# A change to a kernel

A Trainium2 kernel in raw Bass. Each change is traced through the code before it is run; then its result is given, and at the end why.

## The inputs

From the reference program:

~~~python
D_MODEL = 1024
BATCH = 1
SEQ = 512
DEPTH = 2
N_A_LAYERS = DEPTH // 2
N_B_LAYERS = DEPTH - N_A_LAYERS
CONV_WIDTH = 31
D_FF = 2816
FFN_CONV_WIDTH = 3
N_HEADS = 8
HEAD_DIM = 64
V_DIM = 2 * HEAD_DIM
Q_BLOCK = 128
EPS = 1e-6
NEG_INF = -1e30
kernel_name = "yoco_conformer_diffattn_convffn"
_drawn_inputs = setup_inputs
def setup_inputs(seed: int = 0) -> dict:
    key = jax.random.key(seed)
    ks = iter(jax.random.split(key, 40))
    def nrm(shape, scale):
        return jax.random.normal(next(ks), shape, jnp.float32) * scale
    def gain(shape):
        return 1.0 + 0.05 * jax.random.normal(next(ks), shape, jnp.float32)
    na, nbl, d = N_A_LAYERS, N_B_LAYERS, D_MODEL
    qk_width = N_HEADS * 2 * HEAD_DIM
    v_width = N_HEADS * V_DIM
    return {
        "x": nrm((BATCH, SEQ, d), 1.0),
        "conv_norm_g": gain((na, d)),
        "conv_pw1_w": nrm((na, d, 2 * d), d ** -0.5),
        "conv_pw1_b": nrm((na, 2 * d), 0.02),
        "conv_dw_w": nrm((na, CONV_WIDTH, d), CONV_WIDTH ** -0.5),
        "conv_dw_b": nrm((na, d), 0.02),
        "conv_ln_g": gain((na, d)),
        "conv_ln_b": nrm((na, d), 0.02),
        "conv_pw2_w": nrm((na, d, d), d ** -0.5),
        "conv_pw2_b": nrm((na, d), 0.02),
        "kv_norm_g": gain((d,)),
        "w_k": nrm((d, qk_width), d ** -0.5),
        "w_v": nrm((d, v_width), d ** -0.5),
        "k_norm_g": gain((HEAD_DIM,)),
        "attn_norm_g": gain((nbl, d)),
        "w_q": nrm((nbl, d, qk_width), d ** -0.5),
        "q_norm_g": gain((nbl, HEAD_DIM)),
        "lambda_q1": nrm((nbl, HEAD_DIM), 0.1),
        "lambda_k1": nrm((nbl, HEAD_DIM), 0.1),
        "lambda_q2": nrm((nbl, HEAD_DIM), 0.1),
        "lambda_k2": nrm((nbl, HEAD_DIM), 0.1),
        "subln_g": gain((nbl, V_DIM)),
        "w_o": nrm((nbl, v_width, d), v_width ** -0.5),
        "ffn_norm_g": gain((DEPTH, d)),
        "ffn_w_in": nrm((DEPTH, d, 2 * D_FF), d ** -0.5),
        "ffn_dw_w": nrm((DEPTH, FFN_CONV_WIDTH, 2 * D_FF), FFN_CONV_WIDTH ** -0.5),
        "ffn_dw_b": nrm((DEPTH, 2 * D_FF), 0.02),
        "ffn_w_out": nrm((DEPTH, D_FF, d), D_FF ** -0.5),
    }
def setup_inputs(seed=0):
    import zlib
    import numpy as np
    out = dict(_drawn_inputs(seed))
    spreads = {}
    factors = {'conv_ln_b': 2.674,
     'k_norm_g': 3.409,
     'attn_norm_g': 3.393,
     'q_norm_g': 2.799,
     'lambda_k1': 4.885,
     'lambda_q2': 5.458,
     'lambda_k2': 8.0,
     'ffn_dw_b': 2.812}
    for name, (base, spread) in spreads.items():
        noise = np.random.default_rng([zlib.crc32(name.encode()), seed]).standard_normal(out[name].shape)
        drawn = base * np.exp(spread * noise) if base else spread * noise
        out[name] = __import__('jax').numpy.asarray(drawn.astype(out[name].dtype))
    for name, factor in factors.items():
        out[name] = (out[name] * factor).astype(out[name].dtype)
    return out
~~~

## The kernel

This version passes the check below. Parts that the changes do not touch are left out, as marked.

~~~python
import math
from contextlib import ExitStack, contextmanager
import numpy as np
import concourse.bass as bass
from concourse import mybir
F32 = mybir.dt.float32
F32R = mybir.dt.float32r
BF16 = mybir.dt.bfloat16
ALU = mybir.AluOpType
ACT = mybir.ActivationFunctionType
AX_X = mybir.AxisListType.X
P = 128
D = 1024
SEQ = 512
KT = D // P
TB = SEQ // P
TAPS = 31
D_FF = 2816
FT = D_FF // P
FTAPS = 3
HEADS = 8
HD = 64
VD = 2 * HD
EPS = 1e-6
NEG = -1e30
LAM_INIT = 0.8 - 0.6 * math.exp(-0.3)
RING = 2
SLOT = KT * 2 * P
TILE0 = 2
GROUPS = HEADS // 2
CHUNKS = [KT, KT, FT - 2 * KT]
DVE_TILES = [0, 1, 2]
PE_TILES = [3, 4, 5, 6, 7]
PHASES = 4
CH = P // PHASES
OFFSETS = (TAPS + PHASES - 2) // PHASES + 1
BAND_COLS = OFFSETS * P
# ... lines 38 to 44 stand in the diff
SB_BANDS = 3
XG_BANDS = 7
BAND_AT = (PHASES - 1) * CH
Dblock = 3
HOMES = SB_BANDS + RAW_BANDS + XG_BANDS
AGAIN = [n for n in range(HOMES) if not SB_BANDS <= n < SB_BANDS + RAW_BANDS]
LN_ORDER = [0, 1, 2, 3, 4, 5, 6, 7]
LN_FIRST = 3
LN_EARLY = 6
PARAM_WIDTHS = [
    ("conv_norm_g", KT), ("pw1_b", 2 * KT), ("dw_w", KT * TAPS), ("dw_b", KT), ("ln_g", KT), ("ln_b", KT),
    ("pw2_b", KT), ("kv_norm_g", KT), ("attn_norm_g", KT), ("ffn_norm_g", 2 * KT), ("ffn_dw_w", 2 * 2 * FT * FTAPS),
    ("ffn_dw_b", 2 * 2 * FT), ("k_norm_g", 1), ("q_norm_g", 1), ("subln_g", 1),
]
PARAM_AT = {}
N_PARAMS = 0
for _name, _width in PARAM_WIDTHS:
    PARAM_AT[_name] = N_PARAMS
    N_PARAMS += _width
def unit_plan():
    first, widths = {}, []
    def phase(name, count, width=SLOT):
        first[name] = len(widths)
        widths.extend([width] * count)
    def ffn(layer):
        for c, tiles in enumerate(CHUNKS):
            phase(("in", layer, c), tiles)
            phase(("out", layer, c), KT // 2, tiles * 2 * P)
# ... lines 73 to 85 left out
SET_OF = {b: n for n, blocks in enumerate(SETS) for b in blocks}
# ... lines 87 to 97 left out
FILL = {q: [("part",) + divmod(n, PART) for n in (2 * q, 2 * q + 1)] for q in range(10)}
for n in range(4 * HELD):
    FILL.setdefault(10 + 10 * n // (4 * HELD), []).append(("held",) + divmod(n, HELD))
# ... lines 101 to 106 left out
def attention_schedule(dense, step):
    for i in range(LEAD + 24 * GROUPS):
        dense(*(divmod(i, 24) if i < 24 * GROUPS else (GROUPS, i - 24 * GROUPS)))
        if i >= LEAD:
            h, slot = divmod(i - LEAD, 12)
            for name in SLOTS[slot]:
                if name not in LATE:
                    step(h, name)
                elif h:
                    step(h - 1, name)
    for n, name in enumerate(LATE):
        dense(GROUPS, LEAD + n)
        step(HEADS - 1, name)
# ... lines 120 to 131 left out
        before = self.base + self.count
# ... lines 133 to 137 left out
def trunk(nc, x_t, stream, params, lambdas, out_t):
    with ExitStack() as ctx:
# ... lines 140 to 145 left out
        def put(name, at, shape, dtype=F32):
# ... lines 147 to 149 left out
        x, at = put("x", top, [P, KT, SEQ])
        xg_band, _ = put("xg_band", at, [P, XG_BANDS * BAND_COLS])
        xg_hi, at = put("xg_hi", at, [P, KT, SEQ], F32R)
        xg_lo, at = put("xg_lo", at, [P, KT, SEQ], F32R)
        w_raw, at = put("w_raw", at, [P, RING, SLOT])
        w_hi, at = put("w_hi", at, [P, RING, SLOT], F32R)
        w_lo, at = put("w_lo", at, [P, RING, SLOT], F32R)
        wo_hi = xg_hi.rearrange("p (j k) s -> p j (k s)", j=2)
        wo_lo = xg_lo.rearrange("p (j k) s -> p j (k s)", j=2)
        par, at = put("par", at, [P, N_PARAMS])
        ident, at = put("ident", at, [P, P])
        ones, at = put("ones", at, [P, P])
        ident16, at = put("ident16", at, [P, P], BF16)
        mask16, at = put("mask16", at, [P, P], BF16)
        small, at = put("small", at, [P, 128])
        conv_area = -(-at // HOME) * HOME
        at = conv_area
        act_hi, at = put("act_hi", at, [P, KT, SEQ], F32R)
        act_lo, area = put("act_lo", at, [P, KT, SEQ], F32R)
# ... lines 169 to 191 left out
        sq, at = put("sq", area, [P, 2, SEQ])
        sq_sum, at = put("sq_sum", at, [P, SEQ])
        rs, at = put("rs", at, [P, SEQ])
        ms, own_area = put("ms", at, [P, SEQ])
        UP = SEQ + FTAPS - 1
        ffn_u, at = put("ffn_u", own_area, [P, 4, UP])
        ffn_t, at = put("ffn_t", at, [P, 4, SEQ])
        CP = SEQ + TAPS - 1
        conv_u, at = put("conv_u", conv_area, [P, KT, CP])
        u2, at = put("u2", at, [P, BANDS, PHASE_COLS])
        assert at <= area
        conv_a, at = put("conv_a", own_area, [P, 2, SEQ])
        conv_b, at = put("conv_b", at, [P, SEQ])
        conv_c, at = put("conv_c", at, [P, KT, SEQ])
        ln_sq, at = put("ln_sq", at, [P, 2, SEQ])
        band_sb, at = put("band_sb", at, [P, max(SB_BANDS * BAND_COLS, Dblock * BAND)])
        dblock = band_sb[:, 0:Dblock * BAND].rearrange("p (n c) -> p n c", n=Dblock)
        taken, at = put("taken", at, [P, CH])
        neg_shift = conv_a[:, 0, :]
        sum_sq, at = put("sum_sq", at, [P, SEQ])
# ... lines 212 to 216 left out
        lam_in, at = put("lam_in", at, [P, 4, HD])
        lam_prod, at = put("lam_prod", at, [P, 2, HD])
        v_both, at = put("v_both", area, [P, 2, 2, TB, 2 * VD], F32R)
        v_hi, v_lo = v_both[:, 0], v_both[:, 1]
        k_sb, at = put("k_sb", at, [P, 2, TB, 2 * P])
        q_sb, at = put("q_sb", at, [P, 2, TB, 2 * P])
        kq_sq, at = put("kq_sq", at, [P, TB, 2 * P])
        kT_hi, at = put("kT_hi", at, [P, SEQ], F32R)
        kT_lo, at = put("kT_lo", at, [P, SEQ], F32R)
        qT_hi, at = put("qT_hi", at, [P, SEQ], F32R)
        qT_lo, at = put("qT_lo", at, [P, SEQ], F32R)
        dT_hi, at = put("dT_hi", at, [P, 10 * P], F32R)
        dT_lo, at = put("dT_lo", at, [P, 10 * P], F32R)
        prob, at = put("prob", at, [P, 2, 2, SEQ])
        o_sb, at = put("o_sb", at, [P, TB, VD])
        bank = [ctx.enter_context(nc.psum_tensor(f"bank{n}", [P, SEQ], F32)) for n in range(8)]
        CONV = (4, 5, 6)
# ... lines 234 to 237 left out
        band = nc.dram_tensor("band", (len(PE_TILES), P, BAND), F32, kind="Internal").ap()
        band_rows = nc.dram_tensor("band_rows", (BANDS * P, BAND_COLS), F32, kind="Internal").ap()
# ... lines 240 to 253 left out
        tiles = sem("tiles")
# ... lines 255 to 285 left out
        band_set = [sem(f"band_set{n}") for n in range(len(PE_TILES))]
        band_copied = [sem(f"band_copied{n}") for n in range(len(PE_TILES))]
        band_in = [sem(f"band_in{n}") for n in range(HOMES)]
        band_used = sem("band_used")
        band_out = sem("band_out")
        u_split = sem("u_split")
        last_split = sem("last_split")
# ... lines 293 to 298 left out
        rest_summed = sem("rest_summed")
# ... lines 300 to 343 left out
        def band_slot(n):
            return n if n < HOMES else AGAIN[(n - HOMES) % len(AGAIN)]
        def band_home(n):
            at = band_slot(n)
            if at < SB_BANDS:
                home = band_sb
            elif at < SB_BANDS + RAW_BANDS:
                home, at = w_raw.rearrange("p j c -> p (j c)"), at - SB_BANDS
            else:
                home, at = xg_band, at - SB_BANDS - RAW_BANDS
            return home[:, at * BAND_COLS:(at + 1) * BAND_COLS]
        def band_count(n):
            return 16 * sum(band_slot(i) == band_slot(n) for i in range(n + 1))
        def band_last(n):
            return max(i for i in range(n) if band_slot(i) == band_slot(n))
        block = ctx.enter_context(nc.Block())
        @block.sync
        def _(sp):
            sp.dma_start(par[:, 0:FIRST_PARAMS], params[:, 0:FIRST_PARAMS]).then_inc(par_in, 16)
            sp.dma_start(w_raw[:, 0, 0:SLOT // 2], stream[:, 0:SLOT // 2]).then_inc(w_first, 16)
            for k in range(KT):
                sp.dma_start(x[:, k, :], x_t[k * P:(k + 1) * P, :]).then_inc(x_in[k], 16)
                if k == 1:
                    sp.dma_start(w_raw[:, 0, SLOT // 2:SLOT], stream[:, SLOT // 2:SLOT]).then_inc(w_in[0], 16)
            sp.dma_start(w_raw[:, 1, :], stream[:, STARTS[1]:STARTS[2]]).then_inc(w_in[1], 16)
            sp.dma_start(par[:, FIRST_PARAMS:N_PARAMS], params[:, FIRST_PARAMS:N_PARAMS]).then_inc(par_rest, 16)
            sp.dma_start(lam_in, lambdas).then_inc(lam_in_sem, 16)
            def store_band(tile):
                sp.wait_ge(band_made, tile + 1)
# ... lines 373 to 379 stand in the diff
                    sp.dma_start(bass.AP(band_rows.tensor, (tile * PHASES * P + r * CH) * BAND_COLS,
                                         [[BAND_COLS, CH], [P * BAND_COLS, PHASES], [1, BAND_COLS]]),
                                 bass.AP(band.tensor, tile * P * BAND + r * CH, [[BAND, CH], [CH * BAND, PHASES], [1, BAND_COLS]])
                                 ).then_inc(band_copied[tile], 16)
            def load_unit(n):
                sp.wait_ge(w_lo_done, n - RING + 1)
                sp.dma_start(w_raw[:, n % RING, :], stream[:, STARTS[n]:STARTS[n + 1]]).then_inc(w_in[n % RING], 16)
            load_unit(2)
            load_unit(3)
            load_unit(4)
            store_band(0)
            store_band(1)
            copy_bands(0)
            load_unit(5)
            copy_bands(1)
            store_band(2)
            store_band(3)
            load_unit(6)
            store_band(4)
            copy_bands(2)
            load_unit(7)
# ... lines 401 to 408 stand in the diff
                    sp.wait_ge(tiles, TILE0 + 2 * KT)
# ... lines 410 to 417 stand in the diff
                if n == HOMES + SB_BANDS:
                    for j in range(RING):
                        sp.wait_ge(band_used, SB_BANDS + 2 + j)
                        sp.dma_start(w_raw[:, j, :], stream[:, STARTS[KT + j]:STARTS[KT + j + 1]]).then_inc(w_in[j], 16)
            n = KT + RING
            while n < UNITS:
                width = WIDTHS[n]
                count = 1
                while n + count < UNITS and WIDTHS[n + count] == width and n + count != FIRST["wo"]:
                    count += 1
                if n == FIRST["wo"]:
                    for u, pair in enumerate(WO_PAIRS):
                        sp.wait_ge(w_lo_done, n + u - RING + 1)
                        sp.dma_start(w_raw[:, u % RING, :], stream[:, STARTS[n + pair]:STARTS[n + pair + 1]]
                                     ).then_inc(w_in[u % RING], 16)
                    n += len(WO_PAIRS)
                    continue
                assert n % RING == 0 and count % RING == 0
                with sp.Fori(0, count // RING) as i:
                    for j in range(RING):
                        sp.wait_ge(w_lo_done, n + j - RING + 1 + RING * i)
                        sp.dma_start(w_raw[:, j, 0:width],
# ... lines 440 to 442 left out
            for k in range(KT):
                sp.wait_ge(x_new, 3 * KT + k + 1)
                sp.dma_start(out_t[k * P:(k + 1) * P, :], x[:, k, :]).then_inc(out_s, 16)
            sp.wait_ge(out_s, 16 * KT)
        @block.gpsimd
        def _(pool):
# ... lines 449 to 462 left out
            pool.memset(dblock[:, :, BAND_AT + TAPS * CH:BAND], 0.0).then_inc(band_edges, 1)
# ... lines 464 to 476 left out
            for g in range(PHASES):
                for r in range(PHASES):
                    at = conv_u[g * CH:(g + 1) * CH, KT - 1, r:CP:PHASES]
                    got = pool.tensor_copy(u2[r * CH:(r + 1) * CH, BANDS - PHASES + g, 0:at.shape[-1]], at)
            got.then_inc(last_split, 1)
# ... lines 482 to 495 left out
            def step(h, name):
# ... lines 497 to 501 left out
            attention_schedule(dense, step)
        @block.scalar
        def _(act):
# ... lines 505 to 508 left out
            def split_weights(n, j):
                act.wait_ge(w_in[j], (n - j) * (16 // RING) + 16)
                act.wait_ge(tiles, TILE0 + 2 * n - 2)
                act.activation(w_hi[:, j, :], w_raw[:, j, :], ACT.Copy).then_inc(w_hi_done, 1)
            def split_gained(n, parts):
                j = n % RING
                if 0 in parts:
                    act.wait_ge(w_in[j], (n - j) * (16 // RING) + 16)
                    act.wait_ge(tiles, TILE0 + 2 * n - 2)
                for k in (2 * part + i for part in parts for i in range(2)):
                    cols = slice(k * 2 * P, (k + 1) * 2 * P)
                    got = act.activation(w_hi[:, j, cols], w_raw[:, j, cols], ACT.Copy, scale=p(row_gain[n], k))
                    if k % 2:
                        got.then_inc(w_hi_part, 1)
            def xg_tile(stage, k, square=True):
                scale = p(gains[stage][0], gains[stage][1] + k) if gains[stage] else 1.0
                act.activation(xg_hi[:, k, :], x[:, k, :], ACT.Copy, scale=scale).then_inc(xg_hi_done, 1)
# ... lines 526 to 537 left out
            act.activation(w_hi[:, 0, 0:SLOT // 2], w_raw[:, 0, 0:SLOT // 2], ACT.Copy).then_inc(w_first_hi, 1)
# ... lines 539 to 543 left out
            for k in range(KT):
                act.wait_ge(x_in[k], 16)
                xg_tile("conv", k, square=False)
                if k == 1:
                    act.wait_ge(w_in[0], 16)
                    act.activation(w_hi[:, 0, SLOT // 2:SLOT], w_raw[:, 0, SLOT // 2:SLOT], ACT.Copy).then_inc(w_hi_done, 1)
                for n in squares.get(k, ()):
                    first_square(n)
            split_weights(1, 1)
# ... lines 553 to 555 left out
            split_weights(2, 0)
            act.wait_ge(par_rest, 16)
            for m in range(KT):
                act.wait_ge(c_g, m + 1)
                act.activation(conv_a[:, 1, :], conv_a[:, 1, :], ACT.Sigmoid, bias=p("pw1_b", KT + m)).then_inc(c_sig, 1)
                if 0 < m < KT - 2:
                    split_weights(m + 2, m % RING)
                if m == KT - 1:
                    continue
                act.wait_ge(c_u, m + 1)
                if m in PE_TILES:
                    act.wait_ge(pad_done, 2)
                    n = PHASES * (m - PE_TILES[0])
                    for g in range(PHASES):
                        for r in range(PHASES):
                            at = conv_u[g * CH:(g + 1) * CH, m, r:CP:PHASES]
                            got = act.activation(u2[r * CH:(r + 1) * CH, n + g, 0:at.shape[-1]], at, ACT.Copy)
                    got.then_inc(u_split, 1)
                else:
                    act.activation(conv_c[:, m, :], conv_u[:, m, 0:SEQ], ACT.Identity, bias=p("dw_b", m),
                                   scale=p("dw_w", m * TAPS)).then_inc(c_tap, 1)
            def shifted_square(i):
                act.wait_ge(xs_done, i + 1)
# ... lines 579 to 596 stand in the diff
            act.wait_ge(var_done, 1)
            act.activation(ln_s, ln_v, ACT.Sqrt, bias=eps).then_inc(std_done, 1)
            fetch_table(ACT.Silu)
            for k in range(KT):
                act.wait_ge(y_n, k + 1)
                act.activation(conv_c[:, k, :], conv_c[:, k, :], ACT.Silu, bias=p("ln_b", k),
                               scale=p("ln_g", k)).then_inc(y_s, 1)
                act.wait_ge(y_s, k + 1)
                act.activation(act_hi[:, k, :], conv_c[:, k, :], ACT.Copy).then_inc(a_hi_done, 1)
            def residual_units(first, count, stage, ahead=1):
                for u in range(count):
                    n = first + u
                    split = n + ahead
                    if split in row_gain:
                        pass
                    elif split < UNITS and n != FIRST["pw2"]:
                        split_weights(split, split % RING)
                    if stage is not None:
                        for k in (2 * u, 2 * u + 1):
                            act.wait_ge(x_new, SQ[stage] - KT + k + 1)
                            xg_tile(stage, k)
                    if split == FIRST["kqv"]:
                        split_gained(split, range(4))
            residual_units(FIRST["pw2"], KT // 2, "ffn0")
            def split_rest(j):
                n = FIRST["in", 1, 0] + j
                act.wait_ge(tiles, TILE0 + 2 * n - 2)
                act.activation(w_hi[:, j, PART * 2 * P:SLOT], w_raw[:, j, PART * 2 * P:SLOT], ACT.Copy).then_inc(w_hi_done, 1)
            def projection_end():
                for k in range(KT):
                    act.wait_ge(x_new, SQ["ffn1"] - KT + k + 1)
                    if k == 0:
                        act.wait_ge(tiles, TILE0 + 2 * FIRST["wo"] + 2)
# ... lines 630 to 633 left out
            def ffn(layer, next_stage):
                for c, count in enumerate(CHUNKS):
# ... lines 636 to 638 left out
                    if c == 0:
                        if layer == 0:
                            split_weights(n0 + 1, 1)
                        mean_square(1 if layer == 0 else 3)
                    def unit(i, j):
# ... lines 644 to 653 left out
                        split_weights(n + 2, j)
                        act.wait_ge(prod_done, f + 1)
                        act.activation(act_hi[:, bass.ds(t - t0, 1), :], ffn_t[:, 2 * j + 1, :].rearrange("p (a b) -> p a b", a=1),
                                       ACT.Copy).then_inc(a_hi_done, 1)
# ... lines 658 to 664 left out
            def dense(g, q):
                if g == GROUPS:
                    if q == 0:
                        split_weights(FIRST["wo"] + 1, 1)
                    if q in (3, 4, 8, 9):
                        j, half = divmod((3, 4, 8, 9).index(q), 2)
                        n = FIRST["wo"] + RING + j
                        cols = slice(half * SLOT // 2, (half + 1) * SLOT // 2)
                        if half == 0:
                            act.wait_ge(w_in[j], (n - j) * (16 // RING) + 16)
                            act.wait_ge(tiles, TILE0 + 2 * FIRST["wo"])
                        got = act.activation(wo_hi[:, j, cols], w_raw[:, j, cols], ACT.Copy)
                        if half == 1:
                            got.then_inc(w_hi_done, 1)
                    if q in (14, 18):
# ... lines 680 to 683 left out
                        act.activation(w_hi[:, j, 0:PART * 2 * P], w_raw[:, j, 0:PART * 2 * P], ACT.Copy).then_inc(w_hi_first, 1)
                    return
                n = FIRST["kqv"] + 3 * g + q // 8
                if n + 1 == FIRST["wo"]:
                    if q % 8 == 0:
                        act.sem_inc(w_hi_done, 3 * GROUPS)
                        split_weights(n + 1, (n + 1) % RING)
# ... lines 691 to 695 left out
                u, part = divmod(q, 4)
# ... lines 697 to 699 left out
                if u < 2 and part % 2 == 1:
                    act.wait_ge(tiles, TILE0 + 2 * n + part // 2 + 1)
# ... lines 702 to 709 left out
                if u == 2 and part % 2 == 1:
                    act.wait_ge(tiles, TILE0 + 2 * n + part // 2 + 1)
                    for b in (part - 1, part):
                        got = act.activation(v_hi[:, g % 2, b, :], bank[2 * (n % RING) + part // 2][:, (b % 2) * 2 * P:(b % 2 + 1) * 2 * P],
                                             ACT.Copy, scale=rs_t[:, b:b + 1])
                    got.then_inc(v_hi_s, 1)
            def d_hi(h, n):
                act.wait_ge(dt_done, 3 * h + n + 1)
                for b in SETS[n]:
                    w = (b + 1) * P
                    got = act.activation(dT_hi[:, TRI[b]:TRI[b] + w], bank[6][:, COLUMN[b]:COLUMN[b] + w], ACT.Copy)
# ... lines 721 to 729 left out
            def step(h, name):
                if name == "turn K":
                    act.wait_ge(turned, 2 * h + 1)
                    act.activation(kT_hi[:, :], bank[7][:, :], ACT.Copy, scale=p("k_norm_g")).then_inc(turned_hi, 1)
                elif name == "turn Q":
                    act.wait_ge(turned, 2 * h + 2)
                    act.activation(qT_hi[:, :], bank[6][:, :], ACT.Copy, scale=gq8).then_inc(turned_hi, 1)
# ... lines 737 to 742 left out
                elif name == "turn output":
                    act.wait_ge(oT_done, h + 1)
                    act.activation(act_hi[:, h, :], bank[7][:, :], ACT.Copy, scale=gsub).then_inc(oT_h, 1)
# ... lines 746 to 749 left out
            attention_schedule(dense, step)
# ... lines 751 to 753 left out
        def _(dve):
            own = Own(dve, dve_own)
            sub = ALU.subtract
            def split_weights(n, j):
                dve.wait_ge(w_hi_done, n + 1)
                dve.tensor_tensor(w_lo[:, j, :], w_raw[:, j, :], w_hi[:, j, :].bitcast(F32), sub).then_inc(w_lo_done, 1)
# ... lines 760 to 774 left out
            own.mark(dve.memset(u2[:, :, PHASE_COLS - 1:PHASE_COLS], 0.0))
# ... lines 776 to 802 left out
            split_weights(1, 1)
# ... lines 804 to 812 left out
            def convolve(count):
                for n, t in taps[:count]:
                    m = DVE_TILES[n]
                    if t == TAPS:
# ... lines 817 to 819 left out
                        dve.tensor_tensor(conv_c[:, m, :], conv_c[:, m, :], conv_b, ALU.add).then_inc(c_done, 1)
                        continue
                    src = conv_u[:, m, t:t + SEQ]
# ... lines 823 to 834 left out
                    chain = conv_b if which else conv_c[:, m, :]
# ... lines 836 to 838 left out
            def make_band(tile):
# ... lines 840 to 843 left out
                dve.tensor_tensor(dblock[:, tile % Dblock, BAND_AT:BAND_AT + TAPS * CH].rearrange("p (t c) -> p t c", c=CH),
                                  p("dw_w", PE_TILES[tile] * TAPS, TAPS).rearrange("p (t c) -> p t c", c=1).broadcast_to([P, TAPS, CH]),
                                  taken.rearrange("p (t c) -> p t c", t=1).broadcast_to([P, TAPS, CH]),
                                  ALU.mult).then_inc(band_made, 1)
            for m in range(KT):
# ... lines 849 to 851 left out
                dve.wait_ge(tiles, TILE0 + 2 * m + 1)
# ... lines 853 to 855 left out
                dve.wait_ge(tiles, TILE0 + 2 * m + 2)
                dve.tensor_tensor(conv_a[:, 1, :], bank[2 * j + 1][:, :], rs, ALU.mult).then_inc(c_g, 1)
                if m == 0:
                    split_weights(2, 0)
                else:
                    convolve(2)
                own.wait(a)
                dve.wait_ge(c_sig, m + 1)
                dve.sem_inc(banks_free, 1)
                if m == 0:
                    dve.wait_ge(par_rest, 16)
                    dve.wait_ge(const_ready, 4)
                    dve.tensor_reduce(taken, ident.rearrange("p (b c) -> p c b", c=CH), AX_X, ALU.add).then_inc(taken_set, 1)
                dve.scalar_tensor_tensor(out=conv_u[:, m, TAPS - 1:CP], in0=conv_a[:, 0, :], scalar=p("pw1_b", m),
                                         in1=conv_a[:, 1, :], op0=ALU.add, op1=ALU.mult).then_inc(c_u, 1)
                for tile in {0: (0, 1), 1: (2, 3), 2: (4,)}.get(m, ()):
                    make_band(tile)
                convolve({0: 2, 1: 2, 2: 3}.get(m, 4))
                if 0 < m < KT - 2:
                    split_weights(m + 2, j)
            convolve(4)
            dve.wait_ge(lam_in_sem, 16)
            own.wait(own.mark(dve.tensor_tensor(lam_prod, lam_in[:, 0:2], lam_in[:, 2:4], ALU.mult)))
            dve.tensor_reduce(lam_sum, lam_prod, AX_X, ALU.add).then_inc(lam_summed, 1)
            own.mark(dve.tensor_scalar(gq8, p("q_norm_g"), HD ** -0.5, None, ALU.mult))
            own.mark(dve.tensor_scalar(gsub, p("subln_g"), 1.0 - LAM_INIT, None, ALU.mult))
            def shift(i):
                k = LN_ORDER[i]
# ... lines 884 to 892 stand in the diff
                    dve.wait_ge(c_done, k + 1)
                    got = dve.tensor_tensor(xs[:, i % 2, :], conv_c[:, k, :], neg_shift, ALU.add)
                got.then_inc(xs_done, 1)
            def add_rest(i):
                dve.wait_ge(xs_done, i + 1)
                other = sum_rest if i > LN_FIRST + 1 else xs[:, (i - 1) % 2, :]
                if i > LN_FIRST + 1:
                    dve.wait_ge(rest_summed, i - LN_FIRST - 1)
                dve.tensor_tensor(sum_rest, other, xs[:, i % 2, :], ALU.add).then_inc(rest_summed, 1)
            def take_square(i):
                dve.wait_ge(xs_sq, i + 1)
                if i > 1:
                    dve.wait_ge(sq_taken, i)
                dve.tensor_tensor(sum_sq, sum_sq if i > 1 else ln_sq[:, 0, :], ln_sq[:, i % 2, :],
                                  ALU.add).then_inc(sq_taken, 2 if i == 1 else 1)
            convolve(sum(n < LN_FIRST for n, t in taps))
            dve.wait_ge(c_done, LN_FIRST)
            own.wait(own.mark(dve.tensor_tensor(sum_first, conv_c[:, 0, :], conv_c[:, 1, :], ALU.add)))
            dve.tensor_tensor(sum_first, sum_first, conv_c[:, 2, :], ALU.add).then_inc(first_summed, 1)
            convolve(len(taps))
            split_weights(KT, 0)
            dve.wait_ge(shift_mm, 1)
# ... lines 915 to 935 stand in the diff
                    return own.mark(dve.tensor_tensor(conv_c[:, k, :], conv_c[:, k, :], neg_mean, ALU.add))
                return own.mark(dve.scalar_tensor_tensor(out=conv_c[:, k, :], in0=conv_c[:, k, :], scalar=p("dw_b", k), in1=neg_mean,
                                                         op0=ALU.add, op1=ALU.add))
            dve.wait_ge(rest_stat, 1)
            own.wait(own.mark(dve.tensor_scalar(ln_d, bank[REST][:, 0:TB], 1.0 / D, None, ALU.mult)))
            own.wait(own.mark(dve.tensor_tensor(ln_d2, ln_d, ln_d, ALU.mult)))
            dve.wait_ge(sq_stat, KT - LN_EARLY + 1)
            own.wait(own.mark(dve.scalar_tensor_tensor(out=ln_v, in0=bank[STAT][:, 0:TB], scalar=1.0 / D, in1=ln_d2,
                                                       op0=ALU.mult, op1=sub)))
            dve.tensor_scalar(ln_v, ln_v, 0.0, None, ALU.max).then_inc(var_done, 1)
            dve.wait_ge(std_done, 1)
            own.wait(own.mark(dve.reciprocal(ln_r, ln_s)))
            dve.tensor_tensor(ln_diag, ident[:, :].rearrange("p (b d) -> p b d", b=1).broadcast_to([P, TB, P]),
                              ln_r.rearrange("p (b d) -> p b d", d=1).broadcast_to([P, TB, P]), ALU.mult).then_inc(diag_done, 1)
            dve.wait_ge(delta_mm, 1)
            own.wait(own.mark(dve.scalar_tensor_tensor(out=neg_mean, in0=bank[DELTA][:, :], scalar=-1.0 / D, in1=neg_shift,
                                                       op0=ALU.mult, op1=ALU.add)))
            ahead = 3
            centred = [centre(k) for k in range(ahead)]
            dve.wait_ge(rstd_mm, 1)
            for k in range(KT + 1):
                if k < KT:
                    own.wait(centred[k])
                    dve.tensor_tensor(conv_c[:, k, :], conv_c[:, k, :], bank[RSTD][:, :], ALU.mult).then_inc(y_n, 1)
                if k + ahead < KT:
                    centred.append(centre(k + ahead))
                if k >= 1:
                    dve.wait_ge(a_hi_done, k)
                    dve.tensor_tensor(act_lo[:, k - 1, :], conv_c[:, k - 1, :], act_hi[:, k - 1, :].bitcast(F32),
                                      sub).then_inc(a_lo_done, 1)
            def residual_units(first, stage, bias=None):
                for u in range(KT // 2):
# ... lines 968 to 970 left out
                    elif n + 1 < UNITS and n != FIRST["pw2"]:
                        split_weights(n + 1, (n + 1) % RING)
                    for j in range(2):
                        k = 2 * u + j
                        dve.wait_ge(tiles, TILE0 + 2 * n + j + 1)
# ... lines 976 to 997 left out
            def projection_end():
                dve.wait_ge(part_added, 4)
                for k in range(KT):
                    dve.wait_ge(tiles, TILE0 + 2 * FIRST["wo"] + k + 1)
# ... lines 1002 to 1012 left out
            def ffn(layer, next_stage):
                own.wait(own.mark(dve.memset(ffn_u[:, :, 0:FTAPS - 1], 0.0)))
                if layer == 0:
                    split_weights(FIRST["in", layer, 0] + 1, 1)
                inverse_root(2 if layer == 0 else 4)
                for c, count in enumerate(CHUNKS):
# ... lines 1019 to 1021 left out
                    def unit(i, j, split=True):
                        n, f, t = n0 + j + 2 * i, f0 + j + 2 * i, t0 + j + 2 * i
                        for s in range(2):
                            dve.wait_ge(tiles, TILE0 + 2 * n + s + 1)
# ... lines 1026 to 1029 left out
                            if s == 0 and split:
                                split_weights(n + 1, 1 - j)
# ... lines 1032 to 1035 left out
                            own.wait(own.mark(dve.scalar_tensor_tensor(
                                out=v, in0=u[:, 1:1 + SEQ], scalar=p("ffn_dw_w", w + 1), in1=v,
                                op0=ALU.mult, op1=ALU.add)))
                            dve.scalar_tensor_tensor(out=v, in0=u[:, 0:SEQ], scalar=p("ffn_dw_w", w), in1=v,
# ... lines 1040 to 1056 left out
            def dense(g, q):
                if g == GROUPS:
                    if q == 2:
                        split_weights(FIRST["wo"] + 1, 1)
# ... lines 1061 to 1064 left out
                    if q in (6, 7, 11, 12):
                        j, half = divmod((6, 7, 11, 12).index(q), 2)
# ... lines 1067 to 1078 left out
                if n + 1 == FIRST["wo"]:
                    if q % 8 == 4:
                        split_weights(n + 1, (n + 1) % RING)
# ... lines 1082 to 1098 left out
                u, part = divmod(q, 4)
# ... lines 1100 to 1135 left out
            def differ(h, n):
# ... lines 1137 to 1142 left out
                rows = slice(lo, hi, hi - 1 - lo if hi - lo > 1 else 1)
                total = prob_sum.rearrange("p (b c) -> p b c", c=2)
                own.wait(own.mark(dve.reciprocal(inv[:, h % 2, rows, :], total[:, rows, :])))
                own.wait(own.mark(dve.scalar_tensor_tensor(out=ratio[:, rows], in0=inv[:, h % 2, rows, 1], scalar=neg_lam,
                                                           in1=total[:, rows, 0], op0=ALU.mult, op1=ALU.mult)))
# ... lines 1148 to 1152 left out
            def step(h, name):
# ... lines 1154 to 1191 left out
            attention_schedule(dense, step)
# ... lines 1193 to 1195 left out
        def _(pe):
            def weights(w, j, k, m):
                return w[:, j, (k * 2 + m) * P:(k * 2 + m + 1) * P]
            def passes(out, j, m, k, hi, lo, first, last, whi=w_hi, wlo=w_lo):
                for s, (w, v) in enumerate(((whi, hi), (whi, lo), (wlo, hi))):
                    got = pe.matmul(out, weights(w, j, k, m), v[:, k, :], start=(k == first and s == 0),
                                    stop=(k == last and s == 2), skip_group_check=True)
# ... lines 1203 to 1206 left out
            def unit(n, j, hi, lo, count, late=0, ready=None, between=None, at=None, begun=False, each=None):
# ... lines 1208 to 1217 left out
                for m, k in order:
# ... lines 1219 to 1221 left out
                    if k == count - 1:
                        got.then_inc(tiles, 1)
# ... lines 1224 to 1230 left out
            def square_add(k):
                pe.wait_ge(sq_done, SQ["ffn1"] + k + 1)
                pe.matmul(bank[NORM][:, :], ones[:, :], sq[:, k % 2, :], start=(k == 0), stop=(k == KT - 1),
                          skip_group_check=True).then_inc(norm_mm if k == KT - 1 else sq_added, 1)
            def xg_ready(stage):
                return lambda k: pe.wait_ge(xg_lo_done, XG[stage] + k + 1)
            pe.wait_ge(dve_const, 1)
            pe.wait_ge(const_ready, 4)
            pe.sem_inc(tiles, TILE0)
            for _ in range(WARM):
                pe.matmul(bank[0][:, 0:P], ident[:, :], ones[:, :], start=True, stop=True)
            def first_ready(k):
                if k == KT // 2:
                    begin(0)
                xg_ready("conv")(k)
            unit(0, 0, xg_hi, xg_lo, KT, 4, first_ready, begun=True)
            unit(1, 1, xg_hi, xg_lo, KT, between=lambda: square_sum(0), at=1)
            with pe.Fori(1, KT // 2) as i:
                for j in range(2):
                    unit(2 * i + j, j, xg_hi, xg_lo, KT)
            def square_stat(squares, first=False, last=False):
                for t in range(TB):
# ... lines 1253 to 1273 stand in the diff
            pe.wait_ge(sq_taken, LN_EARLY)
            square_stat(sum_sq, first=True)
            pe.wait_ge(xs_sq, KT - 1)
            square_stat(ln_sq[:, 0, :])
            pe.wait_ge(rest_summed, KT - LN_FIRST - 1)
            for t in range(TB):
                got = pe.matmul(bank[REST][:, t:t + 1], sum_rest[:, t * P:(t + 1) * P], ones[:, 0:1],
                                start=(t == 0), stop=True, skip_group_check=True)
            got.then_inc(rest_stat, 1)
            pe.wait_ge(xs_sq, KT)
# ... lines 1284 to 1290 stand in the diff
                unit(first + 1, 1, hi, lo, count)
                unit(first + 2, 0, hi, lo, count)
                unit(first + 3, 1, hi, lo, count)
            residual_units(FIRST["pw2"], act_hi, act_lo, KT, KT, lambda k: pe.wait_ge(a_lo_done, 2 + k + 1))
            def ffn(layer):
                hi, lo = xg_hi, xg_lo
                for c, count in enumerate(CHUNKS):
                    n0 = FIRST["in", layer, c]
                    i0 = 0
                    if c == 0:
                        if layer == 0:
                            unit(n0, 0, hi, lo, KT, 2, xg_ready("ffn0"), lambda: square_sum(1), KT - 3)
                        else:
                            unit(n0, 0, hi, lo, KT, 2, xg_ready("ffn1"), each=lambda k: k in SQUARE_AT and square_add(SQUARE_AT[k]))
                        unit(n0 + 1, 1, hi, lo, KT)
                        i0 = 1
                    with pe.Fori(i0, count // 2) as i:
                        for j in range(2):
                            unit(n0 + 2 * i + j, j, hi, lo, KT)
                    a0 = 2 + KT + layer * FT + sum(CHUNKS[:c])
                    residual_units(FIRST["out", layer, c], act_hi, act_lo, count, 2, lambda k: pe.wait_ge(a_lo_done, a0 + k + 1))
            ffn(0)
            def dense(g, q):
                if g == GROUPS:
                    for kind, tile, k in FILL.get(q, []):
# ... lines 1316 to 1333 left out
                u, b = divmod(at // 2, 4)
# ... lines 1335 to 1339 left out
                for k in range(at % 2 * 4, at % 2 * 4 + 4):
                    if g == 0 and at < 2:
                        xg_ready("kqv")(k)
                    for s, (v, w) in enumerate(((xg_hi, w_hi), (xg_hi, w_lo), (xg_lo, w_hi))):
                        got = pe.matmul(out, v[:, k, b * P:(b + 1) * P], w[:, j, k * 2 * P:(k + 1) * 2 * P],
                                        start=(k == 0 and s == 0 and (g, at) != (0, 2)), stop=(k == KT - 1 and s == 2),
                                        skip_group_check=True)
                if q % 4 == 3:
                    got.then_inc(tiles, 1)
                if g == 0 and q == 2:
                    pe.wait_ge(sq_added, 2 + 3 * KT)
                    for t in range(TB):
                        last = pe.matmul(bank[NORM][:, t:t + 1], sq_sum[:, t * P:(t + 1) * P], ones[:, 0:1],
                                         start=True, stop=True, skip_group_check=True)
# ... lines 1354 to 1361 left out
            def scores(h, n):
# ... lines 1363 to 1366 left out
                for b in SETS[n]:
                    qs = slice(b * P, (b + 1) * P)
                    for s, (q, k) in enumerate(((qT_hi, kT_hi), (qT_hi, kT_lo), (qT_lo, kT_hi))):
                        for c in range(2):
                            rows = slice(c * HD, (c + 1) * HD)
                            pe.matmul(block(c, b), q[rows, qs], k[rows, 0:(b + 1) * P],
                                      start=(s == 0 and b == SETS[n][0]), stop=False, skip_group_check=True)
                for c in range(2):
                    for b in SETS[n]:
                        pe.matmul(block(c, b)[:, b * P:(b + 1) * P], ident16[:, :], mask16[:, :], start=False, stop=True,
                                  skip_group_check=True).then_inc(s_done, 1)
            def product(h, half):
                g, r = divmod(h, 2)
# ... lines 1380 to 1382 left out
                for b in (2 * half, 2 * half + 1):
                    of = bank[OUT[b]][:, b % 2 * 2 * VD:(b % 2 + 1) * 2 * VD].rearrange("p (s d) -> p s d", s=2)
                    for k in range(b + 1):
                        at = TRI[b] + k * P
                        pe.matmul(of, dT_hi[:, at:at + P], v_both[:, :, g % 2, k, cols], start=(k == 0), stop=(k == b),
                                  skip_group_check=True)
                        got = pe.matmul(of[:, 0, :], dT_lo[:, at:at + P], v_hi[:, g % 2, k, cols], start=False,
                                        stop=(k == b), skip_group_check=True)
                got.then_inc(o_done, 1)
            def step(h, name):
                g, r = divmod(h, 2)
# ... lines 1394 to 1432 left out
            attention_schedule(dense, step)
            pe.wait_ge(oT_l, HEADS)
            for tile in range(4):
                passes(bank[tile][:, :], tile // 2, tile % 2, KT - 1, act_hi, act_lo, 0, KT - 1, wo_hi, wo_lo).then_inc(tiles, 1)
            for m in range(3):
# ... lines 1438 to 1440 left out
                passes(bank[WO_LAST[m]][:, :], m // 2, m % 2, KT - 1, act_hi, act_lo, PART, KT - 1).then_inc(tiles, 1)
# ... lines 1442 to 1444 left out
            got.then_inc(tiles, 1)
# ... lines 1446 to 1450 left out
def unit_block(w, rows, columns):
    w = w[rows[0] * P:(rows[0] + rows[1]) * P]
    w = np.concatenate([w[:, c * P:(c + 1) * P] for c in columns], axis=1)
    return w.reshape(rows[1], P, 2 * P).transpose(1, 0, 2).reshape(P, rows[1] * 2 * P)
def stream_of(i):
    blocks = []
    pairs = [(2 * u, 2 * u + 1) for u in range(KT // 2)]
    def ffn(layer):
        done = 0
        for tiles in CHUNKS:
            blocks.extend(unit_block(i["ffn_w_in"][layer], (0, KT), (done + t, FT + done + t)) for t in range(tiles))
            blocks.extend(unit_block(i["ffn_w_out"][layer], (done, tiles), c) for c in pairs)
            done += tiles
# ... lines 1464 to 1466 left out
    blocks.extend(unit_block(w, (0, KT), c) for c in pairs for w in (i["w_k"], i["w_q"][0], i["w_v"]))
# ... lines 1468 to 1470 left out
def kernel(**inputs):
# ... lines 1472 to 1493 left out
    out = nc.dram_tensor("out_t", (D, SEQ), F32, kind="ExternalOutput").ap()
    trunk(nc, *args, out)
    got = _run(nc, [arrays], core_ids=[0]).results[0]["out_t"]
    return np.ascontiguousarray(got.T).reshape(1, SEQ, D)
~~~

## The check

Each version is built for the chip and then run in the instruction-level simulator with its race detector on. The run must end, and the outputs must be finite and agree with the reference within bounds. A version can fail by a data race, a semaphore race, a deadlock, NaN or inf, wrong values, a read of memory that it has not written, or a refusal by the build. The simulator fills memory that was never written with NaN and refuses most reads of bytes that still belong to an earlier tile. The race detector takes semaphore waits and drains, with what follows from them, as order. Queue order serves between TensorE's matmuls and transposes, except in the row-tile case below; on another engine it does not order a compute instruction's write after an earlier compute instruction's read, whatever the distance. It also counts as data races, when nothing orders them, two engines on one PSUM bank and 32-partition quadrant, reads included; two matmuls from different row tiles of one tiling mode into one bank and quadrant; and two Pool instructions in which different Q7 cores both read or both write the same 16 partitions, the cores being counted from each operand's start partition. A wait on an engine's compute instruction covers its earlier compute instructions. Most reads of SBUF or PSUM bytes last written under another tensor's name are refused, padding included.

## Change 1, to the kernel above

~~~diff
--- before.py
+++ after.py
@@ -38,7 +38,11 @@
 BAND = (OFFSETS * PHASES + PHASES - 1) * CH
 PHASE_SEQ = SEQ // PHASES
 PHASE_COLS = PHASE_SEQ + OFFSETS - 1
-BANDS = PHASES * len(PE_TILES)
+TILE_SETS = [(0, 1), (2,), (3, 4)]
+STEPS = [(g, tiles) for tiles in TILE_SETS for g in range(PHASES)]
+BAND_ORDER = [(tile, g) for g, tiles in STEPS for tile in tiles]
+BANDS = len(BAND_ORDER)
+STEP_END = [max(n for n, step in enumerate(STEPS) if tile in step[1]) + 1 for tile in range(len(PE_TILES))]
 FIRST_PARAMS = 3 * KT
 WARM = 14
 RAW_BANDS = 3
@@ -373,7 +377,9 @@
                 sp.dma_start(bass.AP(band.tensor, tile * P * BAND, [[BAND, P], [1, BAND]]), dblock[:, tile % Dblock, :]
                              ).then_inc(band_set[tile], 16)
             def load_band(n):
-                sp.dma_start(band_home(n), band_rows[n * P:(n + 1) * P, :]).then_inc(band_in[band_slot(n)], 16)
+                tile, g = BAND_ORDER[n]
+                row = (tile * PHASES + g) * P
+                sp.dma_start(band_home(n), band_rows[row:row + P, :]).then_inc(band_in[band_slot(n)], 16)
             def copy_bands(tile):
                 sp.wait_ge(band_set[tile], 16)
                 for r in range(PHASES):
@@ -401,8 +407,8 @@
             copy_bands(3)
             copy_bands(4)
             for n in range(HOMES):
-                if n % PHASES == 0:
-                    sp.wait_ge(band_copied[n // PHASES], 16 * PHASES)
+                if BAND_ORDER[n][1] == 0:
+                    sp.wait_ge(band_copied[BAND_ORDER[n][0]], 16 * PHASES)
                 if n == SB_BANDS:
                     sp.wait_ge(w_lo_done, KT)
                 if n == SB_BANDS + RAW_BANDS:
@@ -410,8 +416,8 @@
                 load_band(n)
             n = HOMES
             while n < BANDS:
-                if n % PHASES == 0:
-                    sp.wait_ge(band_copied[n // PHASES], 16 * PHASES)
+                if BAND_ORDER[n][1] == 0:
+                    sp.wait_ge(band_copied[BAND_ORDER[n][0]], 16 * PHASES)
                 sp.wait_ge(band_used, band_last(n) + 1)
                 load_band(n)
                 n += 1
@@ -579,18 +585,21 @@
                 if i >= 2:
                     act.wait_ge(sq_taken, i - 1)
                 act.activation(ln_sq[:, i % 2, :], xs[:, i % 2, :], ACT.Square).then_inc(xs_sq, 1)
-            for n in range(BANDS):
-                tile, g = divmod(n, PHASES)
-                act.wait_ge(band_used, n + 1)
+            used = 0
+            for n, (g, tiles_of) in enumerate(STEPS):
+                used += len(tiles_of)
+                act.wait_ge(band_used, used)
+                k = PE_TILES[tiles_of[0]]
                 for e in range(PHASES):
-                    got = act.activation(conv_c[g * CH:(g + 1) * CH, PE_TILES[tile], e:SEQ:PHASES],
-                                         bank[CONV[n % len(CONV)]][(PHASES - 1 - e) * CH:(PHASES - e) * CH, 0:PHASE_SEQ], ACT.Copy)
+                    rows = bank[CONV[n % len(CONV)]][(PHASES - 1 - e) * CH:(PHASES - e) * CH, 0:len(tiles_of) * PHASE_SEQ]
+                    got = act.activation(conv_c[g * CH:(g + 1) * CH, k:k + len(tiles_of), e:SEQ:PHASES],
+                                         rows.rearrange("p (t c) -> p t c", c=PHASE_SEQ), ACT.Copy)
                 got.then_inc(band_out, 1)
-                if n in (10, 13):
-                    split_weights(KT + n % 2, n % 2)
-                for i in {16: (0, 1), 17: (2, 3), 18: (4,), 19: (5,)}.get(n, ()):
+                if n in (4, 7):
+                    split_weights(KT + n // 7, n // 7)
+                for i in {8: (0, 1, 2), 9: (3, 4, 5)}.get(n, ()):
                     shifted_square(i)
-                if n == BANDS - 2:
+                if n == len(STEPS) - 2:
                     fetch_table(ACT.Sqrt)
             shifted_square(KT - 2)
             shifted_square(KT - 1)
@@ -884,9 +893,9 @@
                 if i >= 2:
                     dve.wait_ge(xs_sq, i - 1)
                 if i > LN_FIRST + 1:
-                    dve.wait_ge(rest_summed, i - LN_FIRST - 1)
+                    dve.wait_ge(rest_summed, max(1, i - LN_FIRST - 2))
                 if k in PE_TILES:
-                    dve.wait_ge(band_out, PHASES * (k - PE_TILES[0] + 1))
+                    dve.wait_ge(band_out, STEP_END[k - PE_TILES[0]])
                     got = dve.scalar_tensor_tensor(out=xs[:, i % 2, :], in0=conv_c[:, k, :], scalar=p("dw_b", k), in1=neg_shift,
                                                    op0=ALU.add, op1=ALU.add)
                 else:
@@ -915,21 +924,21 @@
             own.wait(own.mark(dve.tensor_scalar(neg_shift, bank[NORM][:, :], -1.0 / (LN_FIRST * P), None, ALU.mult)))
             shift(0)
             shift(1)
-            split_weights(KT + 1, 1)
+            shift(2)
             take_square(1)
-            shift(2)
             shift(3)
             take_square(2)
-            take_square(3)
             shift(4)
             add_rest(4)
-            take_square(4)
+            take_square(3)
             shift(5)
             add_rest(5)
+            take_square(4)
             take_square(5)
+            split_weights(KT + 1, 1)
             shift(6)
+            shift(7)
             add_rest(6)
-            shift(7)
             add_rest(7)
             def centre(k):
                 if k in DVE_TILES:
@@ -1253,21 +1262,23 @@
                     got = pe.matmul(bank[STAT][:, t:t + 1], squares[:, t * P:(t + 1) * P], ones[:, 0:1],
                                     start=(first and t == 0), stop=last, skip_group_check=True)
                 got.then_inc(sq_stat, 1)
-            for n in range(BANDS):
-                tile, g = divmod(n, PHASES)
-                if tile < len(PE_TILES) - 1:
-                    pe.wait_ge(u_split, tile + 1)
-                else:
-                    pe.wait_ge(last_split, 1)
-                pe.wait_ge(band_in[band_slot(n)], band_count(n))
-                if n >= len(CONV):
-                    pe.wait_ge(band_out, n - len(CONV) + 1)
-                for o in range(OFFSETS):
-                    got = pe.matmul(bank[CONV[n % len(CONV)]][:, 0:PHASE_SEQ],
-                                    band_home(n)[:, o * P:(o + 1) * P], u2[:, n, o:o + PHASE_SEQ],
-                                    start=o == 0, stop=o == OFFSETS - 1, skip_group_check=True)
-                got.then_inc(band_used, 1)
-                if n == 13:
+            n = 0
+            for step, (g, tiles_of) in enumerate(STEPS):
+                if step >= len(CONV):
+                    pe.wait_ge(band_out, step - len(CONV) + 1)
+                for at, tile in enumerate(tiles_of):
+                    if tile < len(PE_TILES) - 1:
+                        pe.wait_ge(u_split, tile + 1)
+                    else:
+                        pe.wait_ge(last_split, 1)
+                    pe.wait_ge(band_in[band_slot(n)], band_count(n))
+                    for o in range(OFFSETS):
+                        got = pe.matmul(bank[CONV[step % len(CONV)]][:, at * PHASE_SEQ:(at + 1) * PHASE_SEQ],
+                                        band_home(n)[:, o * P:(o + 1) * P], u2[:, tile * PHASES + g, o:o + PHASE_SEQ],
+                                        start=(at == 0 and o == 0), stop=o == OFFSETS - 1, skip_group_check=True)
+                    got.then_inc(band_used, 1)
+                    n += 1
+                if step == 8:
                     pe.wait_ge(first_summed, 1)
                     pe.matmul(bank[NORM][:, :], ones[:, :], sum_first, start=True, stop=True).then_inc(shift_mm, 1)
                     pe.wait_ge(banks_free, RING + KT)
@@ -1284,7 +1295,7 @@
             square_stat(ln_sq[:, 1, :], last=True)
             pe.matmul(bank[DELTA][:, :], ones[:, :], sum_rest, start=True, stop=True).then_inc(delta_mm, 1)
             pe.wait_ge(diag_done, 1)
-            pe.wait_ge(band_out, BANDS)
+            pe.wait_ge(band_out, len(STEPS))
             pe.matmul(bank[RSTD][:, :], ones[:, :], ln_diag.rearrange("p b d -> p (b d)"), start=True, stop=True).then_inc(rstd_mm, 1)
             def residual_units(first, hi, lo, count, late, ready):
                 unit(first, 0, hi, lo, count, late, ready)
~~~

### Trace

1. Hunks in order.
   - Constants: `TILE_SETS`, `STEPS` (12 entries), `BAND_ORDER`, `BANDS` (20 again), `STEP_END`.
   - `load_band` maps load index to (tile, g), then to a row of `band_rows`.
   - Both load loops wait `band_copied` by `BAND_ORDER`.
   - Scalar loop runs over steps: `band_used`, CONV banks, `conv_c`, `band_out`, two weight splits, squares, table fetch.
   - `shift`: new `rest_summed` and `band_out` counts.
   - Vector order of shift, square, rest and split calls.
   - Tensor loop: one or two tiles per bank, `u2` index, `start` flag.
   - RSTD's wait becomes `len(STEPS)`.

2. Constants by hand. OFFSETS is 9, BAND_COLS 1152, PHASE_SEQ 128, PHASE_COLS 136. Bands 0..7 alternate tiles 0 and 1 over g 0..3, bands 8..11 are tile 2, and bands 12..19 alternate tiles 3 and 4. `STEP_END` is [4, 4, 8, 12, 12]. `u2` keeps 20 planes, filled by scalar for tiles 0..3 and by Pool at `BANDS - PHASES + g` = 16..19 for tile 4. The new read `u2[:, tile * PHASES + g, ...]` names those planes, behind `u_split` or `last_split`.

3. Is the right DRAM row read, and after its copy? `copy_bands` writes rows `(tile * PHASES + g) * P + r * CH + c`, and `row = (tile * PHASES + g) * P` matches. The g==0 waits fall at loads 0, 1, 8, 12 (first loop) and 13 (second loop), each before any other band of that tile. All five `copy_bands` come earlier on the same queue, each behind `band_set[tile]`, so the stores out of `dblock` have landed before `band_sb` is overwritten. 64 counts from four DMAs means all of them.

4. Band homes. HOMES is 13, and `AGAIN` is slots 0,1,2,6..12. Loads 13, 14, 15 go to slots 0, 1, 2 after `band_used` 1, 2, 3; loads 16..19 go to 6..9 after 7..10. Tensor increments `band_used` in load order, so these counts still name the old occupant. `band_count(13)` is 32, and its DMA follows tensor's wait for 16 on that slot, so no wait can be met by the wrong load.

5. Raw reload. Raw bands 3, 4, 5 take columns 0..3455 of flat `w_raw`. Slot 0 (0..2047) holds bands 3 and 4 and waits `band_used` 5; slot 1 (2048..4095) holds bands 4 and 5 and waits 6. Both cover the last reader.

6. Splits on scalar. `if n in (4, 7)` gives `split_weights(8, 0)` and `split_weights(9, 1)`, since 4 // 7 = 0 and 7 // 7 = 1. The waits are `w_in[0]` ≥ 80 and `w_in[1]` ≥ 80: four earlier increments each, then the reload. Can step 4 starve the reload? The reload needs `band_used` 6, reached at the end of step 2, where tensor needs no `band_out`. Loads 13..15 ahead of it need only 1..3. No cycle there.

7. PSUM. Step s ≥ 3 waits `band_out` ≥ s-2, so step s-3 has been copied out of the same CONV bank. Does the second tile lose or corrupt the first? `start=(at == 0 and o == 0)` clears the bank's bits once. Tile two's first matmul at columns 128..255 then finds clear bits and overwrites, and later offsets add. The Trainium skill's PSUM page gives exactly this idiom for disjoint columns: `first_mm` only on the first matmul in the bank. The two groups also run one after the other. Columns end at 256 of 512.

8. Evacuation. `used` runs 2, 4, 6, 8, 9, 10, 11, 12, 14, 16, 18, 20, so scalar waits for both tiles of a step. Output `conv_c[32 rows, k:k+2, e:512:4]` is 32 × 2 × 128, and the input, 32 × 256, rearranges to the same shape. k is 3, 5, 6, so adjacent planes are the right tiles. Scalar reading PSUM and writing fp32 SBUF is allowed. Tensor is meanwhile in other banks.

9. `xs` reuse. shift(5) overwrites shift 3's slot, read by add_rest(4): wait max(1, 0) = 1. shift(6) overwrites shift 4's, also read by add_rest(4): 1 suffices. shift(7) overwrites shift 5's, read by add_rest(5): 2. Is the weakened wait short anywhere? add_rest(5) reads shift 5's slot and `sum_rest`, not shift 4's, so no. The scalar readers are held by `xs_sq` ≥ i-1. add_rest(6) and (7) after shift(7) read slots 0 and 1, still intact, behind `xs_done` 7 and 8 and `rest_summed` 2 and 3.

10. Squares. take_square(i) leaves `sq_taken` at i+1. Square i waits `sq_taken` ≥ i-1, so the reader of square i-2 is done. Adjacent take_square(4) and (5) are ordered by `sq_taken` 5. Tensor reads `sum_sq` at 6, then `ln_sq` 0 at `xs_sq` 7 and `ln_sq` 1 at 8; nothing in the convolution stage overwrites those afterwards.

11. Cycle hunt across scalar, vector and tensor.
    - Vector waits `shift_mm`, issued after tensor's step 8, which needs `band_out` 6, `first_summed` and `last_split`; vector's earlier split needs scalar step 4.
    - Scalar after step 8 takes squares 0, 1, 2. shift(2) needs `xs_sq` 1, and square 2 needs `sq_taken` 1, from take_square(1) after `xs_sq` 2. These are met.
    - After step 9: square 3 needs shift(3) (`band_out` 4, `xs_sq` 2). Square 4 needs take_square(2) and shift(4) (`xs_sq` 3). Square 5 needs take_square(3), after add_rest(4) and `xs_sq` 4, and shift(5) with `band_out` 8. `band_out` is already 10.
    - take_square(4) and (5) need `xs_sq` 5 and 6, both reached in that block. Only then does shift(6) wait `band_out` 12, which scalar reaches at step 11 without vector. Squares 6 and 7 need `sq_taken` 5 and 6, already given.

12. Moved `split_weights(KT + 1, 1)`. It waits `w_hi_done` 10, from scalar step 7. Until it runs, only the `w_lo_done` ≥ 10 load and tensor's later unit 9 depend on it; neither feeds squares or bands. Count order 9, 10 is kept.

13. Remaining places. RSTD waits 12, the true total of `band_out`. Some bank numbers are left out, but the order NORM matmul, `banks_free` wait, statistics is kept. Names: tensor's loop variable `step` precedes `def step`, which rebinds it; the module-level `tiles` lives in comprehensions only, so the semaphore is untouched. The table fetch at step 10 leaves only Copy and Square before Sqrt.

14. Weighing. No printed count came out short. The riskiest new access is the second tile accumulating in a shared bank, closed by `start=(at == 0 and o == 0)`; next is shift(6) under the weaker wait, closed by `max(1, i - LN_FIRST - 2)` against what add_rest(4) reads. The forecast is a pass.

Verdict before the run: it passes the check (chance of passing: 91 in 100).

### Result

The version passed the check. It also gave the right result on a Trainium2 chip.

## Why change 1 passed

A near version deadlocked:

~~~text
DeadlockException: Deadlock detected!
simulate(): machine quiescent with 41 timeline(s) still parked — deadlock:
  core 0 I-10065: parked on SemWait { wait: SyncWait { sync_type: semaphore, id: 118, ant_name: Some("w_lo_done"), wait_mode: sem_ge_reg, wait_value: None, wait_reg: Some("SP_tmp_202") }, receive_overhead_ns: 0 }
  core 0 I-2791: parked on SemWait { wait: SyncWait { sync_type: semaphore, id: 184, ant_name: Some("rest_summed"), wait_mode: sem_ge_imm, wait_value: Some(3), wait_reg: None }, receive_overhead_ns: 11 }
[cut]
~~~

From that version to this one:

~~~diff
--- before.py
+++ after.py
@@ -894,5 +894,5 @@
                     dve.wait_ge(xs_sq, i - 1)
                 if i > LN_FIRST + 1:
-                    dve.wait_ge(rest_summed, i - LN_FIRST - 1)
+                    dve.wait_ge(rest_summed, max(1, i - LN_FIRST - 2))
                 if k in PE_TILES:
                     dve.wait_ge(band_out, STEP_END[k - PE_TILES[0]])
~~~

The easiest place to break was vector's own queue order. `shift(7)` now comes before `add_rest(6)`, and `rest_summed` rises by one per `add_rest`. When `shift(7)` is reached, only `add_rest(4)` and `add_rest(5)` have been issued, so the count can reach 2.

In the near version the wait was `i - LN_FIRST - 1`, which is 7 - 3 - 1 = 3. The third increment comes from `add_rest(6)`, behind that wait on the same engine. The message shows I-2791 parked on `rest_summed` with `wait_value: Some(3)`. It does not name the call. `add_rest(7)` also waits for 3, but it stands behind `add_rest(6)`, so `shift(7)` is the likely one. The SP wait on `w_lo_done` is likely a follow-on, since vector reaches no later weight split.

The passing line gives max(1, 7 - 3 - 2) = 2. That is also enough for the data: `shift(7)` overwrites `xs` slot 1, last read by `add_rest(5)`, whose increment makes 2. `shift(5)` and `shift(6)` wait for 1, from `add_rest(4)`, the reader of both slots they overwrite.

The deciding rule, from the code and the message, is that a wait on an engine needs its increment issued ahead of it there or on another engine. The chip result is a stated run.

The trace in hindsight. The forecast was right. Step 9 decided it: "shift(7) overwrites shift 5's, read by add_rest(5): 2" recounts correctly, as do the 1s for shifts 5 and 6. It tested only whether the weakened wait was too short. Step 11's cycle hunt ended at `shift(6)` and the last squares, without setting `shift(7)`'s count against the two `add_rest` calls ahead of it, and step 14 named `shift(6)` rather than `shift(7)`. The numbers already there close that gap.

Step 12's account of tensor's unit 9 rested on left-out lines. The result settles that doubt for this run, and the shared-bank accumulation of step 7 as well.

To carry over. When calls on one engine are reordered, recount each semaphore wait against the increments issued ahead of it on that same engine, and then check that the lowered count still covers the last reader of the buffer being overwritten.
